# Repacking of the QKV projection columns into 512-wide units, with per-slot evacuation bookkeeping, per-pair attention anchors and a deferred row rsqrt

A Trainium2 kernel in Tile, reviewed for correctness before it was run.

## The reference

~~~python
import jax, jax.numpy as jnp
from jax import lax
import numpy as np
D_MODEL = 1024
BATCH = 1
SEQ = 512
DEPTH = 2
N_MIXERS = 3
HEAD_DIM = 64
EPS = 1e-6
NEG_INF = -1e30
A_HEADS = D_MODEL // HEAD_DIM
A_WINDOWS = (128, 512, 2048)
A_DILATIONS = (1, 4, 16)
A_GROUPS = len(A_WINDOWS)
ROPE_THETA = 500000.0
ROPE_DIMS = HEAD_DIM // 4
B_CONV_WIDTH = 3
C_Q_HEADS = D_MODEL // HEAD_DIM
C_KV_HEADS = 4
C_THETA = 10000.0
Q_BLOCK = 128
GRID_W = 64
D_FF = 4 * D_MODEL
N_A = len(range(0, DEPTH, N_MIXERS))
N_B = len(range(1, DEPTH, N_MIXERS))
N_C = len(range(2, DEPTH, N_MIXERS))
kernel_name = "hybrid_dilated_conv_axial_gqa_encoder"
def rms_norm(x, g):
    xf = x.astype(jnp.float32)
    y = xf * lax.rsqrt(jnp.mean(xf * xf, axis=-1, keepdims=True) + EPS)
    return (y * g.astype(jnp.float32)).astype(x.dtype)
def rope_angles(pos, dim, theta):
    inv = theta ** (-jnp.arange(0, dim, 2, dtype=jnp.float32) / dim)
    ang = pos.astype(jnp.float32)[:, None] * inv[None, :]
    return jnp.cos(ang), jnp.sin(ang)
def apply_rope(x, cos, sin):
    half = x.shape[-1] // 2
    xf = x.astype(jnp.float32)
    x1, x2 = xf[..., :half], xf[..., half:]
    c, s = cos[:, None, :], sin[:, None, :]
    return jnp.concatenate([x1 * c - x2 * s, x2 * c + x1 * s], axis=-1).astype(x.dtype)
def partial_rope(x, cos, sin):
    return jnp.concatenate([apply_rope(x[..., :ROPE_DIMS], cos, sin), x[..., ROPE_DIMS:]], axis=-1)
def dilated_group(q, k, v, dilation, radius):
    B, S, H, Dh = q.shape
    L = S // dilation
    nb = -(-L // radius)
    Lp = nb * radius
    def split(t):
        t = jnp.moveaxis(t.reshape(B, L, dilation, H, Dh), 2, 1)
        return jnp.pad(t, ((0, 0), (0, 0), (0, Lp - L), (0, 0), (0, 0)))
    def band(t):
        tp = jnp.pad(t, ((0, 0), (0, 0), (radius, radius), (0, 0), (0, 0)))
        tb = tp.reshape(B, dilation, nb + 2, radius, H, Dh)
        return jnp.concatenate([tb[:, :, :-2], tb[:, :, 1:-1], tb[:, :, 2:]], axis=3)
    qb = split(q).reshape(B, dilation, nb, radius, H, Dh)
    kb = band(split(k))
    vb = band(split(v))
    q_idx = jnp.arange(Lp).reshape(nb, radius)
    k_idx = jnp.arange(nb)[:, None] * radius - radius + jnp.arange(3 * radius)[None, :]
    mask = ((jnp.abs(q_idx[:, :, None] - k_idx[:, None, :]) <= radius)
            & (k_idx[:, None, :] >= 0) & (k_idx[:, None, :] < L))
    s = jnp.einsum('bdnqhe,bdnkhe->bdnqhk', qb, kb).astype(jnp.float32) * (HEAD_DIM ** -0.5)
    s = jnp.where(mask[None, None, :, :, None, :], s, NEG_INF)
    mx = jnp.max(s, axis=-1)
    p = jnp.exp(s - mx[..., None])
    den = jnp.sum(p, axis=-1)
    num = jnp.einsum('bdnqhk,bdnkhe->bdnqhe', p, vb.astype(jnp.float32))
    def unsplit(t):
        rest = t.shape[4:]
        t = t.reshape((B, dilation, Lp) + rest)[:, :, :L]
        return jnp.moveaxis(t, 1, 2).reshape((B, S) + rest)
    return unsplit(num), unsplit(den), unsplit(mx)
def mixer_a(h, w_qkv, q_gain, k_gain, w_o, cos, sin):
    B, S, _ = h.shape
    qkv = (h @ w_qkv).reshape(B, S, A_GROUPS, 3, A_HEADS, HEAD_DIM)
    nums, dens, mxs = [], [], []
    for g in range(A_GROUPS):
        dil = A_DILATIONS[g]
        radius = A_WINDOWS[g] // (2 * dil)
        q = partial_rope(rms_norm(qkv[:, :, g, 0], q_gain[g]), cos, sin)
        k = partial_rope(rms_norm(qkv[:, :, g, 1], k_gain[g]), cos, sin)
        v = qkv[:, :, g, 2]
        num, den, mx = dilated_group(q, k, v, dil, radius)
        nums.append(num); dens.append(den); mxs.append(mx)
    mx = jnp.stack(mxs, 0)
    wts = jnp.exp(mx - jnp.max(mx, axis=0, keepdims=True))
    num = jnp.sum(wts[..., None] * jnp.stack(nums, 0), axis=0)
    den = jnp.sum(wts * jnp.stack(dens, 0), axis=0)
    o = (num / den[..., None]).astype(h.dtype).reshape(B, S, D_MODEL)
    return o @ w_o
def mixer_b(h, w_in, conv_w, w_out):
    b_gate, c_gate, xt = jnp.split(h @ w_in, 3, axis=-1)
    u = c_gate * xt
    y = lax.conv_general_dilated(u, conv_w[:, None, :].astype(u.dtype), window_strides=(1,),
                                 padding=((1, 1),), dimension_numbers=('NWC', 'WIO', 'NWC'),
                                 feature_group_count=D_MODEL)
    return (b_gate * y) @ w_out
def axial_rope(x, cos_r, sin_r, cos_c, sin_c):
    half = HEAD_DIM // 2
    return jnp.concatenate([apply_rope(x[..., :half], cos_r, sin_r),
                            apply_rope(x[..., half:], cos_c, sin_c)], axis=-1)
def mixer_c(h, w_qkv, q_gain, k_gain, w_o):
    B, S, _ = h.shape
    rows = S // GRID_W
    row_id = jnp.repeat(jnp.arange(rows), GRID_W)
    col_id = jnp.tile(jnp.arange(GRID_W), rows)
    cos_r, sin_r = rope_angles(row_id, HEAD_DIM // 2, C_THETA)
    cos_c, sin_c = rope_angles(col_id, HEAD_DIM // 2, C_THETA)
    qkv = h @ w_qkv
    nq, nk = C_Q_HEADS * HEAD_DIM, C_KV_HEADS * HEAD_DIM
    q = qkv[..., :nq].reshape(B, S, C_Q_HEADS, HEAD_DIM)
    k = qkv[..., nq:nq + nk].reshape(B, S, C_KV_HEADS, HEAD_DIM)
    v = qkv[..., nq + nk:].reshape(B, S, C_KV_HEADS, HEAD_DIM)
    q = axial_rope(rms_norm(q, q_gain), cos_r, sin_r, cos_c, sin_c)
    k = axial_rope(rms_norm(k, k_gain), cos_r, sin_r, cos_c, sin_c)
    grp = C_Q_HEADS // C_KV_HEADS
    nblk = S // Q_BLOCK
    qb = jnp.moveaxis(q.reshape(B, nblk, Q_BLOCK, C_KV_HEADS, grp, HEAD_DIM), 1, 0)
    def attend(qblk):
        s = jnp.einsum('bqhgd,bkhd->bhgqk', qblk, k).astype(jnp.float32) * (HEAD_DIM ** -0.5)
        p = jax.nn.softmax(s, axis=-1)
        return jnp.einsum('bhgqk,bkhd->bqhgd', p.astype(v.dtype), v)
    o = lax.map(attend, qb)
    o = jnp.moveaxis(o, 0, 1).reshape(B, S, D_MODEL)
    return o @ w_o
def mlp_sq_relu(h, w1, w2):
    return jnp.square(jax.nn.relu(h @ w1)) @ w2
def setup_inputs(seed: int = 0) -> dict:
    key = jax.random.key(seed)
    ks = jax.random.split(key, 20)
    D, Dh = D_MODEL, HEAD_DIM
    nrm = lambda k, shape, fan_in: jax.random.normal(k, shape, jnp.float32) * (fan_in ** -0.5)
    gain = lambda k, shape: 1.0 + 0.02 * jax.random.normal(k, shape, jnp.float32)
    c_cols = (C_Q_HEADS + 2 * C_KV_HEADS) * Dh
    return {
        "x": jax.random.normal(ks[0], (BATCH, SEQ, D), jnp.float32),
        "norm1": gain(ks[1], (DEPTH, D)),
        "norm2": gain(ks[2], (DEPTH, D)),
        "a_wqkv": nrm(ks[3], (N_A, D, A_GROUPS * 3 * D), D),
        "a_q_gain": gain(ks[4], (N_A, A_GROUPS, Dh)),
        "a_k_gain": gain(ks[5], (N_A, A_GROUPS, Dh)),
        "a_wo": nrm(ks[6], (N_A, D, D), D),
        "b_win": nrm(ks[7], (N_B, D, 3 * D), D),
        "b_conv": nrm(ks[8], (N_B, B_CONV_WIDTH, D), B_CONV_WIDTH),
        "b_wout": nrm(ks[9], (N_B, D, D), D),
        "c_wqkv": nrm(ks[10], (N_C, D, c_cols), D),
        "c_q_gain": gain(ks[11], (N_C, Dh)),
        "c_k_gain": gain(ks[12], (N_C, Dh)),
        "c_wo": nrm(ks[13], (N_C, D, D), D),
        "mlp_w1": nrm(ks[14], (DEPTH, D, D_FF), D),
        "mlp_w2": nrm(ks[15], (DEPTH, D_FF, D), D_FF),
    }
def reference(x, norm1, norm2, a_wqkv, a_q_gain, a_k_gain, a_wo, b_win, b_conv, b_wout,
              c_wqkv, c_q_gain, c_k_gain, c_wo, mlp_w1, mlp_w2):
    S = x.shape[1]
    cos, sin = rope_angles(jnp.arange(S), ROPE_DIMS, ROPE_THETA)
    h = x
    for i in range(DEPTH):
        kind, j = i % N_MIXERS, i // N_MIXERS
        y = rms_norm(h, norm1[i])
        if kind == 0:
            y = mixer_a(y, a_wqkv[j], a_q_gain[j], a_k_gain[j], a_wo[j], cos, sin)
        elif kind == 1:
            y = mixer_b(y, b_win[j], b_conv[j], b_wout[j])
        else:
            y = mixer_c(y, c_wqkv[j], c_q_gain[j], c_k_gain[j], c_wo[j])
        h = h + y
        h = h + mlp_sq_relu(rms_norm(h, norm2[i]), mlp_w1[i], mlp_w2[i])
    return h
_drawn_inputs = setup_inputs
def setup_inputs(seed=0):
    import zlib
    import numpy as np
    out = dict(_drawn_inputs(seed))
    spreads = {}
    factors = {'norm1': 2.676, 'a_q_gain': 8.0, 'a_k_gain': 8.0, 'norm2': 3.435}
    for name, (base, spread) in spreads.items():
        noise = np.random.default_rng([zlib.crc32(name.encode()), seed]).standard_normal(out[name].shape)
        drawn = base * np.exp(spread * noise) if base else spread * noise
        out[name] = __import__('jax').numpy.asarray(drawn.astype(out[name].dtype))
    for name, factor in factors.items():
        out[name] = (out[name] * factor).astype(out[name].dtype)
    return out
~~~

## The kernel before

This version passed the check below.

Parts that the change does not touch are left out, as marked.

~~~python
import heapq
from contextlib import ExitStack
import numpy as np
import concourse.bass as bass
import concourse.tile as tile
from concourse import mybir
from concourse._compat import with_exitstack
from concourse.masks import make_identity
F32 = mybir.dt.float32
R32 = mybir.dt.float32r
I32 = mybir.dt.int32
AF = mybir.ActivationFunctionType
ALU = mybir.AluOpType
AX = mybir.AxisListType
PSUM = bass.MemoryType.PSUM
DRAM = bass.MemoryType.DRAM
S = 512
D = 1024
FF = 4096
KT = D // 128
EPS = 1e-6
BIG = 1e30
NPAIR = 8
_C2M = (np.arange(128) + 112) % 128
_KEYC = (32 * np.arange(4)[:, None] + 16 + 16 * (np.arange(128) // 64) + np.arange(128) % 16) % 128
_KEYR = np.arange(128) // 16 % 4
def _constants():
    c = np.arange(128)
    r = np.arange(4)
    t = 4 * _C2M[:, None] + r[None, :]
    inv = (500000.0 ** (-np.arange(0, 16, 2) / 16.0)).astype(np.float32)
    ang = (t.astype(np.float32)[..., None] * inv).astype(np.float32).astype(np.float64)
    cos, sin = np.cos(ang), np.sin(ang)
    rope = np.concatenate([cos, cos, sin, -sin], axis=-1).astype(np.float32)
    m0 = np.zeros((128, 3, 256), np.float32)
    p = np.arange(128)
    for n, b in enumerate((0, 1, 3)):
        tq = 4 * _C2M[32 * b + p % 32] + p // 32
        tk = np.concatenate([4 * _C2M[_KEYC[j]] + _KEYR for j in ((b - 1, b) if b else (0, 3))])
        m0[:, n] = np.where(np.abs(tq[:, None] - tk[None, :]) <= 64, 0.0, BIG)
    m12 = np.zeros((128, 2, 128), np.float32)
    dm = _C2M[:, None] - _C2M[None, :]
    m12[:, 0] = np.where(np.abs(dm) <= 64, 0.0, BIG)
    m12[:, 1] = np.where(dm % 4 == 0, 0.0, BIG)
    return {"rope": rope.reshape(128, 4, 32), "m0": m0, "m12": m12.reshape(128, 256)}
PLACES = [
    dict(sqA=0.52, rsA=0.95, mulA=2.62, dmA=0.05, TA=7.85, dT=0.25, sqB=2.45, rsB=0.95, mulB=3.45, dmB=0.1, TB=6.4, S0=2.85,
         dS=1.0, E0=3.75, X=5.5, lX=2.0, S12=8.1, dS12=0.3, E12=8.7, dE12=0.2, W=10.3, lW=0.35, lF=0.9, N0=11.65, N12=10.75,
         dN=0.04, P=12.45, dP=0.58, gP=0.5, lP=1.6, qA=0, qB=0, pA=0, pB=3, pN=2, vA=0, vB=0, xq=2.7, dxq=0.3, xs=5.35,
         lg=2.48, dlg=0.36, tb=4.6, dtb=0.15, gc=6.7),
    dict(sqA=0.02, rsA=0.87, mulA=1.79, dmA=0.28, TA=4.8, dT=0.19, sqB=0.17, rsB=0.8, mulB=1.07, dmB=0.12, TB=4.05, S0=0.45,
         dS=0.55, E0=1.1, X=3.1, lX=2.2, S12=6.5, dS12=0.24, E12=7.1, dE12=0.2, W=8.9, lW=0.35, lF=0.9, N0=10.25, N12=9.4,
         dN=0.04, P=10.9, dP=0.64, gP=0.9, lP=1.6, qA=0, qB=0, pA=0, pB=3, pN=2, vA=0, vB=12),
    dict(sqA=0.02, rsA=0.87, mulA=1.79, dmA=0.28, TA=4.8, dT=0.19, sqB=0.17, rsB=0.8, mulB=1.07, dmB=0.12, TB=4.05, S0=0.45,
         dS=0.55, E0=1.1, X=3.1, lX=2.8, S12=6.8, dS12=0.24, E12=7.4, dE12=0.2, W=9.2, lW=0.4, lF=1.0, N0=10.7, N12=9.75,
         dN=0.04, P=12.0, dP=0.5, gP=0.45, lP=1.2, qA=0, qB=0, pA=0, pB=3, pN=2, vA=0, vB=9),
]
@with_exitstack
def trunk_kernel(ctx, tc, x, norm1, norm2, wqkv, qgain, kgain, wo, win, conv, wout, w1, w2, c_rope, c_m0, c_m12, out):
    nc = tc.nc
    pe, act, dve, pool, sync = nc.tensor, nc.scalar, nc.vector, nc.gpsimd, nc.sync
    ctx.enter_context(tc.manual_schedule())
    def ptile(p, shape, dt, name, **kw):
        return p.tile(shape, dt, name=name, **kw)
    def f32(ap):
        return ap.bitcast(F32)
    blocks, loads = [], []
    tasks = []
    count, clock, now = [0], [0.0], [0.0]
    def at(pos, fn):
        count[0] += 1
        heapq.heappush(tasks, (pos, count[0], fn))
    def after(d, fn):
        at(now[0] + d, fn)
    const = ctx.enter_context(tc.tile_pool(name="const", bufs=1))
    wp = ctx.enter_context(tc.tile_pool(name="wp", bufs=1))
    dram = ctx.enter_context(tc.tile_pool(name="dram", bufs=1, space=DRAM))
    stacks = {}
    def open_pool(key, side="left", **kw):
        es = stacks.setdefault(key, ExitStack())
        return es.enter_context(tc.tile_pool(name=f"{key}{len(stacks)}", side=side, reuse_waits="tile", **kw))
    def close_pool(key):
        stacks.pop(key).close()
    def add_unit(cols, load, stat_mov, nb, alloc, width, done, begin=None, kblocks=((0, 1), (2, 3), (4, 5), (6, 7)), times=1):
        unit = {}
        ks = [k for b in kblocks for k in b]
        for i, blk in enumerate(kblocks):
            def emit(ws, blk=blk):
                if blk[0] == ks[0]:
                    if begin:
# ... lines 91 to 93 left out
                for n in range(nb):
                    for kt, (wh, wl) in zip(blk, ws):
                        prs = stat_mov(kt, wh, wl, n)
                        for q, (a, b) in enumerate(prs):
                            def mm(n=n, a=a, b=b, st=(kt == ks[0] and q == 0), sp=(kt == ks[-1] and q == len(prs) - 1)):
                                pe.matmul(unit["ps"][n][:, :width], a, b, start=st, stop=sp)
                                if sp:
                                    done(n, unit["ps"][n])
                            ops.append(mm)
                return ops
            size = len(blk) * nb * width * times / 2048.0
            blocks.append(dict(first=len(loads), n=len(blk), emit=emit, start=clock[0], size=size))
            clock[0] += size
            for kt in blk:
                loads.append((cols, lambda raw, kt=kt: load(raw, kt)))
    ident = ptile(const, [128, 128], F32, "ident")
    cols = ptile(const, [128, 64], F32, "cols")
    ones = ptile(const, [128, 128], R32, "ones")
    fold = ptile(const, [128, 32], F32, "fold")
    quad = ptile(const, [128, 4], F32, "quad")
    small = ptile(const, [128, 24], F32, "small")
    rcol, epsq, ss0 = (small[:, 4 * i:4 * i + 4] for i in range(3))
    G1, G2, CW, QG, KG = 0, 16, 32, 56, 59
    def rsqrt(y, v, ti, t):
        dve.tensor_scalar(out=ti.bitcast(I32), in0=v.bitcast(I32), scalar1=1, scalar2=None, op0=ALU.logical_shift_right)
        dve.tensor_scalar(out=y.bitcast(I32), in0=ti.bitcast(I32), scalar1=-1.0, scalar2=1597463007.0, op0=ALU.mult,
                          op1=ALU.add)
        for _ in range(3):
# ... lines 122 to 124 left out
    oTp = open_pool("oT", side="right", bufs=1)
    oT = [ptile(oTp, [128, S], F32, f"oT{p}") for p in range(NPAIR)]
    hgp = open_pool("hgA", side="right", bufs=1)
    hgA = [(ptile(hgp, [128, S], R32, f"hgh{k}"), ptile(hgp, [128, S], R32, f"hgl{k}")) for k in range(KT)]
    ab = open_pool("attn", bufs=1)
    tabA, tabB = (ptile(ab, [128, 2, 4, 3, 2, 16], F32, f"tab{i}") for i in "AB")
    msk0 = ptile(ab, [128, 3, 256], F32, "msk0")
    msk12 = ptile(ab, [128, 256], F32, "msk12")
    rawA = [ptile(ab, [128, 3, 128], F32, f"rawA{r}") for r in range(4)]
    rawB = [ptile(ab, [128, 3, 128], F32, f"rawB{r}") for r in range(4)]
    stA, stB = (ptile(ab, [128, 5, 24], F32, f"st{i}") for i in "AB")
    qk = {}
    for nm, w in (("q0", 512), ("k0", 512), ("q1", 512), ("q2", 512), ("k1", 1024), ("k2", 1024)):
        qk[nm] = (ptile(ab, [128, w], R32, nm + "h"), ptile(ab, [128, w], R32, nm + "l"))
    sm0 = ptile(ab, [128, 2, 4, 256], F32, "sm0")
    sm12 = ptile(ab, [128, 2, 4, 256], F32, "sm12")
# ... lines 141 to 144 left out
    xs = dram.tile([KT, 128, S], F32, name="xs")
    v0d = [dram.tile([4, 128, 2, 2, 64], F32, name=f"v0d{i}") for i in range(NPAIR)]
    xr = x[0].rearrange("(m r) d -> m r d", r=4)
    outr = out[0].rearrange("(m r) d -> m r d", r=4)
    wq5 = wqkv[0].rearrange("k (g w n) -> k g w n", g=3, w=3)
    xt = sm0.rearrange("p a b c -> p (a b) c").rearrange("p (h r) c -> p h r c", h=2)
    def xblk(r, kt):
# ... lines 152 to 154 left out
    def load_x(lo, hi):
        dst = xtile[lo // 512][:, :, lo % 512:lo % 512 + hi - lo]
        sync.dma_start(dst[16:128], xr[0:112, :, lo:hi])
        sync.dma_start(dst[0:16], xr[112:128, :, lo:hi])
    def setup():
        vec = ptile(ab, [16, 128], F32, "vec", tag="tmpO")
        act.dma_start(vec, norm1.rearrange("l (k c) -> (l k) c", c=128))
        load_x(0, 128)
        load_to(1)
# ... lines 164 to 170 left out
        make_identity(nc, ident)
        act.activation(small[:, 12:13], ident[:, 0:1], AF.Exp)
        warm = box["w"] = ptile(psT, [128, 512], F32, "st")
        for i in range(12):
            pe.transpose(warm[:, 128 * (i % 4):128 * (i % 4) + 128], ident, ident)
        pv = ptile(psT, [128, 512], F32, "st")
        pe.transpose(pv[:, :16], vec, ident[:16, :16])
        dve.tensor_copy(cols[:, :16], pv[:, :16])
    def perm_consts():
        v = ident.rearrange("p (a i) -> p a i", a=4)
        dve.tensor_reduce(fold, ident.rearrange("p (a i) -> p i a", a=4), op=ALU.add, axis=AX.X)
        dve.tensor_reduce(quad, v, op=ALU.add, axis=AX.X)
        mark("perm", 0)
    def load_gains(i):
        if i == 0:
# ... lines 186 to 188 left out
        gb, vec = box["gb"], box["v"]
        dst, src = ((gb[:, 0], qgain[0, :, 0:16].partition_broadcast(128)), (gb[:, 1], kgain[0, :, 0:16].partition_broadcast(128)),
                    (box["rope"], c_rope), (vec[40:43, 0:64], qgain[0]), (vec[40:43, 64:128], qgain[0]),
                    (vec[43:46, 0:64], kgain[0]), (vec[43:46, 64:128], kgain[0]),
                    (vec[0:16], norm2.rearrange("l (k c) -> (l k) c", c=128)),
                    (vec[16:40], conv[0].rearrange("w (k c) -> (w k) c", c=128)), (msk0, c_m0), (msk12, c_m12))[i]
        sync.dma_start(dst, src)
        mark("gains", 0)
    def tables(ty):
        need("gains", 0, 3)
        mark("tables", 0)
        gb, rope = box["gb"], box["rope"]
        dst, w = (tabA, ty) if ty < 3 else (tabB, ty - 3)
        g = gb[:, ty % 2, ty // 2]
        for h in range(2):
            dve.tensor_mul(dst[:, :, :, w, h], rope.rearrange("p r (s c) -> p s r c", s=2),
                           g[:, None, None, :].to_broadcast([128, 2, 4, 16]))
    def gain_cols():
        need("gains", 0, 9)
        mark("cols", 0)
        pv = ptile(psT, [128, 512], F32, "st")
        pe.transpose(pv[:, :46], box["v"][:46, :], ident[:46, :46])
        dve.tensor_copy(cols[:, 16:62], pv[:, :46])
        for b in (0, 64):
            dve.memset(cols[b:b + 16, QG:QG + 6], 1.0)
        dve.tensor_scalar_mul(cols[:, QG:QG + 3], cols[:, QG:QG + 3], -0.125)
    def zeros(nm, i):
        v = f32(qk[nm][i]).rearrange("p (r h c) -> p r h c", r=4, h=2)
        pool.memset(v[0:64, :, 1], 0.0)
        pool.memset(v[64:128, :, 0], 0.0)
    box = {}
    def x_squares(r, hf):
        sq = ptile(ab, [128, 512], F32, f"sqx{r}{hf}", tag="sq", bufs=2)
        act.activation(sq, xtile[hf][:, r], AF.Square, accum_out=mxs[:, hf, 0, r:r + 1])
        mark("squares", 0)
    def x_stats():
        need("squares", 0, 8)
        mark("stats", 0)
        dve.tensor_add(ss0, mxs[:, 0, 0, 0:4], mxs[:, 1, 0, 0:4])
        v, ti, t = (mxs[:, 0, 1 + i, 0:4] for i in range(3))
        dve.tensor_scalar(out=v, in0=ss0, scalar1=1.0 / D, scalar2=EPS, op0=ALU.mult, op1=ALU.add)
        dve.tensor_scalar_mul(epsq, v, EPS)
        rsqrt(rcol, v, ti, t)
    def split(hi, lo, src, scale=None, eng=None):
        if scale is None:
            act.copy(hi, src)
            (eng or dve).tensor_sub(lo, src, f32(hi))
        else:
            act.activation(hi, src, AF.Copy, scale=scale)
            dve.scalar_tensor_tensor(lo, src, scale, f32(hi), op0=ALU.mult, op1=ALU.subtract)
    def xT_fill(kt):
        ps = ptile(psT, [128, 512], F32, "st")
        for r in range(4):
            pe.transpose(ps[:, 128 * r:128 * r + 128], xblk(r, kt), ident)
        hi, lo = hgA[kt]
        g = cols[:, G1 + kt:G1 + kt + 1]
        act.activation(hi, ps, AF.Copy, scale=g)
        dve.tensor_copy(oT[kt], ps)
        dve.scalar_tensor_tensor(lo, ps, g, f32(hi), op0=ALU.mult, op1=ALU.subtract)
        if kt == 0:
            for i in range(8):
                pe.transpose(box["w"][:, 128 * (i % 4):128 * (i % 4) + 128], ident, ident)
    st = [dict() for _ in range(NPAIR)]
    def place(p):
        return PLACES[(p > 0) + (p == NPAIR - 1)]
    def evacA(p):
        def f(r, ps):
            need("TA", p - 1, 3)
            (dve.tensor_copy if place(p)["vA"] >> r & 1 else act.copy)(rawA[r].rearrange("p a b -> p (a b)"), ps[:, 0:384])
            mark("evA", p)
        return f
    def evacB(p):
        def f(r, ps):
            need("TB", p - 1, 3)
            (dve.tensor_copy if place(p)["vB"] >> r & 1 else act.copy)(rawB[r].rearrange("p a b -> p (a b)"), ps[:, 0:384])
            mark("evB", p)
        return f
    def evacV(p):
        def f(r, ps):
            if r == 0:
                need("stats", 0, 1)
                st[p]["v"] = ptile(vp, [128, 4, 3, 2, 2, 64], R32, "v")
            v = st[p]["v"][:, r].rearrange("p g h s d -> p (g h) s d")
            split(v[:, :, 0], v[:, :, 1], ps[:, 0:384].rearrange("p (a d) -> p a d", d=64), rcol[:, r:r + 1])
            mark("evV", p)
            if r == 3:
                after(0.4, move_v0)
        def move_v0():
            v0 = st[p]["v0"] = ptile(vp, [128, 4, 2, 128], R32, "v0")
            sync.dma_start(v0d[p].rearrange("r c h s d -> c r (h s d)"),
                           f32(st[p]["v"])[:, :, 0].rearrange("p r h s d -> p r (h s d)"))
            def read(j, a):
                c = (32 * j + 16 + 16 * a) % 128
                sync.dma_start(f32(v0)[64 * a:64 * a + 64, j].rearrange("p h c -> p (h c)"),
                               v0d[p][:, c:c + 16].rearrange("r c h s d -> r c (h s d)"))
                mark("v0", p)
            for j in range(4):
                for a in range(2):
                    after(1.2 + 0.35 * (2 * j + a), lambda j=j, a=a: read(j, a))
        return f
    def norm_sq(raw, stt, ng, r, on_pool):
        n = 64 * ng
        sq = ptile(ab, [128, 512], F32, "sqq", tag="sq", bufs=2)
        v = raw[r].rearrange("p a b -> p (a b)")
        if on_pool:
            pool.tensor_mul(sq[:, :n], v, v)
        else:
            act.activation(sq[:, :n], v, AF.Square)
        dve.tensor_reduce(stt[:, 0, ng * r:ng * r + ng], sq[:, :n].rearrange("p (a b) -> p a b", b=64), op=ALU.add, axis=AX.X)
    def norm_rs(stt, ng):
        dve.scalar_tensor_tensor(stt[:, 1].rearrange("p (r a) -> p r a", r=4), stt[:, 0].rearrange("p (r a) -> p r a", r=4),
                                 1.0 / 64, epsq[:, :, None].to_broadcast([128, 4, ng]), op0=ALU.mult, op1=ALU.add)
        rsqrt(stt[:, 2], stt[:, 1], stt[:, 3], stt[:, 4])
    def norm_mul(raw, stt, ng, tab, r, eng):
        v = raw[r].rearrange("p a (h d) -> p (a h) d", d=64)
        dve.tensor_mul(v, v, stt[:, 2, ng * r:ng * r + ng, None].to_broadcast([128, ng, 64]))
        rot = v[:, :, 0:16]
        of = "P" if eng is pool else ""
        t = ptile(ab, [128, 2, 8, 16], F32, "tmpR" + of, bufs=2)
        tb = tab.rearrange("p s r w h d -> p s r (w h) d")
        eng.tensor_mul(t[:, :, :ng], rot[:, None].to_broadcast([128, 2, ng, 16]), tb[:, :, r])
        t1, t2 = (t[:, i, :ng].rearrange("p n (a d) -> p n a d", a=2) for i in range(2))
        eng.tensor_add(rot.rearrange("p n (a d) -> p n a d", a=2), t1, t2[:, :, ::-1])
    def qk_fill(raw, w, nm, ty):
        ps = ptile(psT, [128, 512], F32, "st")
        for r in range(4):
            o = ps[:, 128 * r:128 * r + 128]
            if nm[1] == "0":
                n = 32 if nm[0] == "q" else 16
                o = ps.rearrange("p (b r c) -> p r b c", r=4, c=n)[:, r]
            pe.transpose(o, raw[r][:, w, :], ident)
        hi, lo = qk[nm]
        g = cols[:, QG + ty // 2 + 3 * (ty % 2):QG + ty // 2 + 3 * (ty % 2) + 1]
        if nm[0] == "q":
            parts = [(hi, lo, ps, g)]
        elif nm == "k0":
            parts = [(hi[:, d0:d0 + n], lo[:, d0:d0 + n], ps[:, s0:s0 + n], g) for d0, s0, n in ((0, 64, 448), (448, 0, 64))]
        else:
            parts = []
            for h in range(2):
                pp = slice(64 * h, 64 * h + 64)
                pv = ps[pp].rearrange("p (r c) -> p r c", r=4)
                parts.append(tuple(t[pp].rearrange("p (r h c) -> p r h c", r=4, h=2)[:, :, h] for t in (hi, lo)) + (pv, g[pp]))
        for h_, l_, v, sc in parts:
            act.activation(h_, v, AF.Copy, scale=sc)
        for h_, l_, v, sc in parts:
            dve.scalar_tensor_tensor(l_, v, sc, f32(h_), op0=ALU.mult, op1=ALU.subtract)
    def q0v(t, h, b):
# ... lines 337 to 341 left out
    def mx(i, n=1):
        return mxs[:, i // 8, i % 8:i % 8 + n].rearrange("p a b -> p (a b)")
    N0, D0, N0S, N12, D0S, D12, F0S, F12, NM, EX, F0 = 0, 1, 2, 3, 4, 5, 6, 7, 8, 9, 12
    def spread(src, n):
        t = ptile(ab, [128, 64], F32, "spread", bufs=2)[:, :4 * n]
        dve.tensor_mul(t.rearrange("p (b a j) -> p b a j", b=4, a=4),
                       src.rearrange("p (j b) -> p b j", b=4)[:, :, None, :].to_broadcast([128, 4, 4, n // 4]),
                       quad[:, None, :, None].to_broadcast([128, 4, 4, n // 4]))
        return t
    def swap(t, n):
        ps = ptile(psT, [128, 512], F32, "st")
        for b in range(4):
            pe.matmul(ps[32 * b:32 * b + 32, :n], fold, t[:, n * b:n * b + n], start=True, stop=True)
        return ps[:, :n].rearrange("p (a j) -> p j a", a=4)
    def S0(bp):
        ps = [ptile(psT, [128, 512], F32, "st") for _ in range(2)]
        (qh, ql), (kh, kl) = qk["q0"], qk["k0"]
        for b2 in range(2):
            b = 2 * bp + b2
            for q, (a, k) in enumerate(((qh, kh), (qh, kl), (ql, kh))):
                for h in range(2):
                    pe.matmul(ps[h][:, 256 * b2:256 * b2 + 256], q0v(a, h, b), k0v(k, h, b), start=(q == 0), stop=(q == 2))
# ... lines 364 to 369 left out
    def S12(r):
# ... lines 371 to 376 left out
        for h in range(2):
            c = slice(4 * h + r, 4 * h + r + 1)
            dve.tensor_tensor_reduce(out=sm12[:, h, r], in0=ps[:, 256 * h:256 * h + 256], in1=msk12, scale=1.0,
                                     scalar=3.0e38, op0=ALU.add, op1=ALU.min, accum_out=mx(N12)[:, c])
    def exps(g, h, b):
        t, m, d = ((sm0, N0, D0), (sm12, N12, D12))[g]
        c = slice(4 * h + b, 4 * h + b + 1)
        act.activation(t[:, h, b], t[:, h, b], AF.Exp, bias=mx(m)[:, c], scale=-1.0, accum_out=mx(d)[:, c])
    def pair_of(i):
        return mx(i, 2).rearrange("p (g n) -> p g n", g=2)
    def twice(ap):
        return ap[:, None, :].to_broadcast([128, 2, 8])
    def stats_over(p):
        ps = swap(st[p].pop("sp0"), 16)
        out = mx(N0S, 4).rearrange("p (q n) -> p q n", q=2)[:, :, 0:8].rearrange("p q (h a) -> p q h a", h=2)
        dve.tensor_copy(out, ps.rearrange("p (q h) a -> p q h a", q=2))
# ... lines 393 to 395 left out
    def weigh2():
        act.activation(mx(EX, 2), mx(EX, 2), AF.Exp)
    def weigh3(p):
        dve.tensor_mul(mx(D0S, 2), mx(EX, 2), mx(D0S, 2))
        dve.tensor_add(mx(NM), mx(D0S), mx(D12))
        dve.reciprocal(mx(NM), mx(NM))
        dve.tensor_mul(pair_of(F0S), pair_of(EX), twice(mx(NM)))
        st[p]["sp1"] = spread(mx(F0S), 8)
    def weights_back(p):
        ps = swap(st[p].pop("sp1"), 8)
        dve.tensor_copy(mx(F0).rearrange("p (h b) -> p h b", h=2), ps)
    def pnorm(g, h, b, on_pool):
# ... lines 408 to 411 left out
        else:
            dve.tensor_scalar_mul(t[:, h, b], t[:, h, b], r)
    def PT(p, h, i):
        ps = ptile(psT, [128, 512], F32, "st")
        for n in range(4):
            if i < 2:
                j = 2 * i + n // 2
                b, half = (((0, 0), (1, 0)), ((1, 1), (2, 0)), ((2, 1), (3, 0)), ((0, 1), (3, 1)))[j][n % 2]
                src = sm0[:, h, b, 128 * half:128 * half + 128]
            else:
                src = sm12[:, h, n, 128 * (i - 2):128 * (i - 2) + 128]
            pe.transpose(ps[:, 128 * n:128 * n + 128], src, ident)
        k = ptc[0] % 3
        ptc[0] += 1
        hi, lo = ptile(ab, [128, 512], R32, "pth", tag=f"pt{k}h"), ptile(ab, [128, 512], R32, "ptl", tag=f"pt{k}l")
        split(hi, lo, ps)
        st[p]["pt", h, i] = (hi, lo)
    ptc = [0]
    def PV(p, h, i, first, last):
        hi, lo = st[p].pop(("pt", h, i))
        if first:
            st[p]["o"] = ptile(psO, [128, 512], F32, "o")
        o = st[p]["o"]
        ops = []
        if i < 2:
            for j in (2 * i, 2 * i + 1):
                ov = o.rearrange("p (r b c) -> p b r c", r=4, c=32)
                ov = ov[:, j:j + 2] if j < 3 else ov[:, 0:4:3]
                ops += [(ov, st[p]["v0"][:, j, h], t[:, 256 * (j % 2):256 * (j % 2) + 256]) for t in (hi, lo)]
        else:
            v = st[p]["v"].rearrange("p r g h s d -> p r g h (s d)")
            for r in range(4):
                c = slice(128 * r, 128 * r + 128)
                vh, vl = v[:, r, i - 1, h, 0:64], v[:, r, i - 1, h, 64:128]
                ops += [(o[0:64, c], a, t[:, c]) for a, t in ((vh, hi), (vh, lo), (vl, hi))]
        for q, (out_, stat, mov) in enumerate(ops):
            pe.matmul(out_, stat, mov, start=first and q == 0, stop=last and q == len(ops) - 1, skip_group_check=True)
        if last:
            t1 = ptile(ab, [64, 512], F32, "tmpO")
            act.copy(t1, o[64:128])
            dve.tensor_add(oT[p][64 * h:64 * h + 64], o[0:64], t1)
    vp = open_pool("vp", bufs=2)
    def load_cols(*parts):
        def f(raw, kt):
            for fn, view in parts:
                sync.dma_start(view(raw), fn(slice(128 * kt, 128 * kt + 128)))
        return f
    def ld_qkv(p, *parts):
        def f(raw, kt):
            for at0, g, w in parts:
                src = wq5[128 * kt:128 * kt + 128, g, w, 128 * p:128 * p + 128]
                n = src.shape[1] if len(src.shape) == 3 else 1
                dst = raw[:, 128 * at0:128 * (at0 + n)]
                sync.dma_start(dst.rearrange("p (n c) -> p n c", n=n) if n > 1 else dst, src)
        return f
    def ps_g(n):
        return ptile(psG, [128, 512], F32, "g")
    def sm_stream(N):
        def f(kt, wh, wl, r):
            hh, hl = (t[:, 128 * r:128 * r + 128] for t in hgA[kt])
            return (hh, wh[:, :N]), (hh, wl[:, :N]), (hl, wh[:, :N])
        return f
    seen = {}
    def mark(name, p):
        seen[name, p] = seen.get((name, p), 0) + 1
    def need(name, p, n):
        assert p < 0 or seen.get((name, p), 0) >= n, f"{name} of pair {p}: {seen.get((name, p), 0)} of {n} issued"
    def attn_tasks(p, tA, tB, c):
        tS = tB
        def put(pos, name, fn, *needs):
            def go():
                for n in needs:
                    need(*n)
                fn()
                mark(name, p)
            at(pos, go)
        for r in range(4):
            put(tA + c["sqA"] + 0.25 * r, "sqA", lambda r=r: norm_sq(rawA, stA, 6, r, r < c["qA"]), ("evA", p, 4))
        put(tA + c["sqA"] + c["rsA"], "rsA", lambda: norm_rs(stA, 6), ("sqA", p, 4), ("stats", 0, 1))
        for r in range(4):
            put(tA + c["mulA"] + c["dmA"] * r, "mulA", lambda r=r: norm_mul(rawA, stA, 6, tabA, r, pool if r < c["pA"] else dve), ("rsA", p, 1), ("tables", 0, 6))
        for i, nm in enumerate(("q0", "k0", "q1")):
            put(tA + c["TA"] + c["dT"] * i, "TA", lambda i=i, nm=nm: qk_fill(rawA, i, nm, i), ("mulA", p, 4), ("cols", 0, 1),
                ("S0", p - 1, 2), ("S12", p - 1, 4))
        for r in range(4):
            put(tB + c["sqB"] + 0.25 * r, "sqB", lambda r=r: norm_sq(rawB, stB, 6, r, r < c["qB"]), ("evB", p, 4))
        put(tB + c["sqB"] + c["rsB"], "rsB", lambda: norm_rs(stB, 6), ("sqB", p, 4))
        for r in range(4):
            put(tB + c["mulB"] + c["dmB"] * r, "mulB", lambda r=r: norm_mul(rawB, stB, 6, tabB, r, pool if r < c["pB"] else dve), ("rsB", p, 1))
        for i, nm in enumerate(("k1", "q2", "k2")):
            put(tB + c["TB"] + c["dT"] * i, "TB", lambda i=i, nm=nm: qk_fill(rawB, i, nm, 3 + i), ("mulB", p, 4),
                ("S12", p - 1, 4))
        for i in range(2):
            put(tS + c["S0"] + c["dS"] * i, "S0", lambda i=i: S0(i), ("TA", p, 3), ("PT", p - 1, 8), ("gains", 0, 11))
            for n in range(4):
                put(tS + c["E0"] + c["dS"] * i + 0.15 * n, "E0", lambda i=i, n=n: exps(0, n // 2, 2 * i + n % 2), ("S0", p, i + 1))
        def sp0():
            st[p]["sp0"] = spread(mx(N0, 2), 16)
        put(tS + c["X"], "X1", sp0, ("E0", p, 8), ("perm", 0, 1))
        put(tS + c["X"] + c["lX"], "X2", lambda: stats_over(p), ("X1", p, 1), ("N0", p - 1, 8))
        for r in range(4):
            put(tS + c["S12"] + c["dS12"] * r, "S12", lambda r=r: S12(r), ("TB", p, 3), ("PT", p - 1, 8))
            for h in range(2):
                put(tS + c["E12"] + c["dE12"] * (2 * r + h), "E12", lambda h=h, r=r: exps(1, h, r), ("S12", p, r + 1))
        w = tS + c["W"]
        put(w, "W1", weigh1, ("E12", p, 8), ("X2", p, 1))
        put(w + 0.1, "W2", weigh2, ("W1", p, 1))
        put(w + c["lW"], "W3", lambda: weigh3(p), ("W2", p, 1))
        put(w + c["lW"] + c["lF"], "W4", lambda: weights_back(p), ("W3", p, 1))
        for n in range(8):
            put(tS + c["N12"] + c["dN"] * n, "N12", lambda n=n: pnorm(1, n // 4, n % 4, n % 4 >= c["pN"]), ("W3", p, 1))
            put(tS + c["N0"] + c["dN"] * n, "N0", lambda n=n: pnorm(0, n // 4, n % 4, n % 4 >= c["pN"]), ("W4", p, 1))
        for n, (h, i) in enumerate([(h, i) for h in range(2) for i in range(4)]):
            s = tS + c["P"] + c["dP"] * n + c["gP"] * (n > 3)
            put(s, "PT", lambda h=h, i=i: PT(p, h, i), ("N12" if i > 1 else "N0", p, 8))
            put(s + c["lP"], "PV", lambda h=h, i=i, n=n: PV(p, h, i, n % 4 == 0, n % 4 == 3), ("PT", p, n + 1), ("evV", p, 4),
                ("v0", p, 8))
    K1 = tuple((k,) for k in range(KT))
    K2 = tuple((k, k + 1) for k in range(0, KT, 2))
    c = PLACES[0]
    at(-1.0, setup)
    for kt in range(KT):
        at(0.75 * kt - 0.7 if kt else -0.95, lambda kt=kt: xT_fill(kt))
    for i in range(11):
        at(c["lg"] + c["dlg"] * i, lambda i=i: load_gains(i))
    for i in range(6):
        at(c["tb"] + c["dtb"] * i, lambda i=i: tables(i))
    at(c["gc"], gain_cols)
    for kt in range(KT):
        at(9.0 + 0.4 * kt, lambda kt=kt: sync.dma_start(xs[kt], oT[kt]))
    for i in range(4):
        at(1.0 + 0.75 * i, lambda i=i: zeros(("k1", "k2")[i // 2], i % 2))
    at(2.0, lambda: pool.memset(f32(ones), 1.0))
    at(2.0, perm_consts)
    for i in range(8):
        at(c["xq"] + c["dxq"] * i, lambda i=i: x_squares(i % 4, i // 4))
    at(c["xs"], x_stats)
    tA, tB = {}, {}
    for p in range(NPAIR):
        add_unit(384, ld_qkv(p, (0, 0, slice(0, 2)), (2, 1, 0)), sm_stream(384), 4, ps_g, 384, evacA(p),
                 kblocks=K1 if p == 0 else K2)
        tA[p] = clock[0]
        add_unit(384, ld_qkv(p, (0, 1, 1), (1, 2, slice(0, 2))), sm_stream(384), 4, ps_g, 384, evacB(p))
        tB[p] = clock[0]
        add_unit(384, ld_qkv(p, (0, slice(0, 3), 2)), sm_stream(384), 4, ps_g, 384, evacV(p))
    for p in range(NPAIR):
        attn_tasks(p, tA[p], tB[p], place(p))
    state = {}
    def open_trunk():
        hp = open_pool("trunk", bufs=1)
        state["hT"] = oT
        state["hg"] = [(ptile(hp, [128, S], R32, f"hgBh{k}"), ptile(hp, [128, S], R32, f"hgBl{k}")) for k in range(KT)]
        state["sqa"] = ptile(hp, [128, S], F32, "sqa")
        state["R"] = ptile(hp, [128, S], F32, "R")
        state["hp"] = hp
        state["tp"] = open_pool("trunk", bufs=2)
    def new_h(n, gcol):
        h = state["hT"][n]
        hi, lo = state["hg"][n]
        g = cols[:, gcol + n:gcol + n + 1]
        sq = ptile(state["tp"], [128, S], F32, "sqh")
        def squares():
            if n == 0:
                state["sq0"] = sq
            else:
                dve.tensor_add(state["sqa"], state["sq0"] if n == 1 else state["sqa"], sq)
        after(0.25, lambda: act.activation(hi, h, AF.Copy, scale=g))
        after(0.5, lambda: dve.scalar_tensor_tensor(lo, h, g, f32(hi), op0=ALU.mult, op1=ALU.subtract))
        after(0.6, lambda: act.activation(sq, h, AF.Square))
        after(0.9, squares)
    def sums(pool_fn):
        hi = ptile(state["tp"], [128, S], R32, "sgh", tag="sgh", bufs=1)
        lo = ptile(state["tp"], [128, S], R32, "sgl", tag="sgl", bufs=1)
        split(hi, lo, state["sqa"])
        def mmf():
            ps = pool_fn(0)
# ... lines 588 to 590 left out
            dve.tensor_scalar(out=v, in0=ps, scalar1=1.0 / D, scalar2=EPS, op0=ALU.mult, op1=ALU.add)
            rsqrt(state["R"], v, ptile(state["tp"], [128, S], F32, "zr"), ptile(state["tp"], [128, S], F32, "zz"))
        return mmf
    def add_sums(t0):
        box = {}
        at(t0 + 1.2, lambda: box.update(f=sums(ps_m)))
        at(t0 + 2.2, lambda: box["f"]())
    def ld_plain(w, c0, n=512):
        def f(raw, kt):
            sync.dma_start(raw[:, :n], w[128 * kt:128 * kt + 128, c0:c0 + n])
        return f
    def sm_T(acts):
# ... lines 603 to 609 left out
    def wo_done(n, ps):
        if n == 0:
            for k in ("vp", "attn"):
                close_pool(k)
            open_trunk()
# ... lines 615 to 628 left out
    def split_o(k):
        need("PV", k, 8)
        split(*hgA[k], oT[k])
    def x_back(k):
        sync.dma_start(oT[k], xs[k])
    for k in range(KT - 1):
        at(clock[0] + (-4.4, -4.0, -2.9, 0.9, 1.3, 1.7, 2.2)[k], lambda k=k: split_o(k))
        at(clock[0] + (8.0 + k if k < 4 else 2.4 + 0.4 * (k - 4)), lambda k=k: x_back(k))
    sm_o = sm_T(lambda kt: hgA[kt])
    add_unit(384, ld_plain(wo[0], 512, 384), sm_o, 3, ps_g, 512, wo_rest, kblocks=((0, 1), (2, 3), (4, 5), (6,)))
    add_unit(512, ld_plain(wo[0], 0), sm_o, 4, ps_g, 512, wo_done, kblocks=((0, 1), (2, 3), (4, 5), (6,), (7,)))
    at(clock[0] - 2.0, lambda: split_o(KT - 1))
    at(clock[0] - 0.3, lambda: x_back(KT - 1))
    add_unit(384, ld_plain(wo[0], 512, 384), sm_o, 3, ps_w1, 512, lambda n, ps: wo_done(4 + n, ps), kblocks=((7,),))
    def ld_four(raw, i):
        sync.dma_start(raw.rearrange("p (k n) -> p k n", k=4),
                       wo[0][512 * i:512 * i + 512, 896:1024].rearrange("(k p) n -> p k n", p=128))
# ... lines 646 to 764 left out
    def ld_conv(j):
        v = win[0].rearrange("k (s n) -> k s n", s=3)
        def f(raw, kt):
            ks = slice(128 * kt, 128 * kt + 128)
            rv = raw[:, 0:384].rearrange("p (s c) -> p s c", s=3)
# ... lines 770 to 793 left out
    NRAW, NW = 4, 6
# ... lines 795 to 829 left out
_INS = ["x", "norm1", "norm2", "a_wqkv", "a_q_gain", "a_k_gain", "a_wo", "b_win", "b_conv", "b_wout", "mlp_w1", "mlp_w2"]
def kernel(**inputs):
# ... lines 832 to 837 left out
    for name, a in given.items():
        arrays[f"in_{name}"] = a
        args.append(nc.dram_tensor(f"in_{name}", a.shape, mybir.dt.from_np(a.dtype), kind="ExternalInput").ap())
    out = nc.dram_tensor("out_0", (1, S, D), F32, kind="ExternalOutput").ap()
# ... lines 842 to 846 left out
~~~

## The change

The QKV stream for head pairs 0 to 4 is regrouped so that most units have a 512-column moving operand instead of 384, giving 21 units in place of 24. `evac_qkv` and `ld_qkv` take a list of (pair, part, slot) blocks and merge neighbours into runs. Attention tasks no longer hang off the unit boundaries but off an explicit `ANCHOR` time per pair, and V readiness is tracked per group. The rsqrt of the row statistics moves into `x_root`, because only the V evacuation needs `rcol`.

~~~diff
--- before.py
+++ after.py
@@ -43,19 +43,20 @@
     m12[:, 0] = np.where(np.abs(dm) <= 64, 0.0, BIG)
     m12[:, 1] = np.where(dm % 4 == 0, 0.0, BIG)
     return {"rope": rope.reshape(128, 4, 32), "m0": m0, "m12": m12.reshape(128, 256)}
 PLACES = [
-    dict(sqA=0.52, rsA=0.95, mulA=2.62, dmA=0.05, TA=7.85, dT=0.25, sqB=2.45, rsB=0.95, mulB=3.45, dmB=0.1, TB=6.4, S0=2.85,
+    dict(sqA=0.52, rsA=0.95, mulA=2.62, dmA=0.05, TA=7.6, dT=0.25, sqB=2.2, rsB=0.95, mulB=3.2, dmB=0.1, TB=6.2, S0=2.6,
          dS=1.0, E0=3.75, X=5.5, lX=2.0, S12=8.1, dS12=0.3, E12=8.7, dE12=0.2, W=10.3, lW=0.35, lF=0.9, N0=11.65, N12=10.75,
-         dN=0.04, P=12.45, dP=0.58, gP=0.5, lP=1.6, qA=0, qB=0, pA=0, pB=3, pN=2, vA=0, vB=0, xq=2.7, dxq=0.3, xs=5.35,
+         dN=0.04, P=12.45, dP=0.58, gP=0.5, lP=1.6, qA=0, qB=0, pA=0, pB=3, pN=2, vA=0, vB=0, xq=2.7, dxq=0.3, xs=5.35, xr=9.4,
          lg=2.48, dlg=0.36, tb=4.6, dtb=0.15, gc=6.7),
     dict(sqA=0.02, rsA=0.87, mulA=1.79, dmA=0.28, TA=4.8, dT=0.19, sqB=0.17, rsB=0.8, mulB=1.07, dmB=0.12, TB=4.05, S0=0.45,
          dS=0.55, E0=1.1, X=3.1, lX=2.2, S12=6.5, dS12=0.24, E12=7.1, dE12=0.2, W=8.9, lW=0.35, lF=0.9, N0=10.25, N12=9.4,
          dN=0.04, P=10.9, dP=0.64, gP=0.9, lP=1.6, qA=0, qB=0, pA=0, pB=3, pN=2, vA=0, vB=12),
     dict(sqA=0.02, rsA=0.87, mulA=1.79, dmA=0.28, TA=4.8, dT=0.19, sqB=0.17, rsB=0.8, mulB=1.07, dmB=0.12, TB=4.05, S0=0.45,
          dS=0.55, E0=1.1, X=3.1, lX=2.8, S12=6.8, dS12=0.24, E12=7.4, dE12=0.2, W=9.2, lW=0.4, lF=1.0, N0=10.7, N12=9.75,
          dN=0.04, P=12.0, dP=0.5, gP=0.45, lP=1.2, qA=0, qB=0, pA=0, pB=3, pN=2, vA=0, vB=9),
 ]
+ANCHOR = (12.0, 36.4, 53.5, 70.0, 86.0, 102.0, 120.0, 138.0)
 @with_exitstack
 def trunk_kernel(ctx, tc, x, norm1, norm2, wqkv, qgain, kgain, wo, win, conv, wout, w1, w2, c_rope, c_m0, c_m12, out):
     nc = tc.nc
     pe, act, dve, pool, sync = nc.tensor, nc.scalar, nc.vector, nc.gpsimd, nc.sync
@@ -224,12 +225,15 @@
     def x_stats():
         need("squares", 0, 8)
         mark("stats", 0)
         dve.tensor_add(ss0, mxs[:, 0, 0, 0:4], mxs[:, 1, 0, 0:4])
-        v, ti, t = (mxs[:, 0, 1 + i, 0:4] for i in range(3))
+        v = mxs[:, 0, 1, 0:4]
         dve.tensor_scalar(out=v, in0=ss0, scalar1=1.0 / D, scalar2=EPS, op0=ALU.mult, op1=ALU.add)
         dve.tensor_scalar_mul(epsq, v, EPS)
-        rsqrt(rcol, v, ti, t)
+    def x_root():
+        need("stats", 0, 1)
+        rsqrt(rcol, *(mxs[:, 0, 1 + i, 0:4] for i in range(3)))
+        mark("root", 0)
     def split(hi, lo, src, scale=None, eng=None):
         if scale is None:
             act.copy(hi, src)
             (eng or dve).tensor_sub(lo, src, f32(hi))
@@ -250,43 +254,52 @@
                 pe.transpose(box["w"][:, 128 * (i % 4):128 * (i % 4) + 128], ident, ident)
     st = [dict() for _ in range(NPAIR)]
     def place(p):
         return PLACES[(p > 0) + (p == NPAIR - 1)]
-    def evacA(p):
+    def evac_qkv(cols_):
+        runs = []
+        for i, (p, part, slot) in enumerate(cols_):
+            if runs and runs[-1][0] == (p, part) and runs[-1][2] + runs[-1][3] == slot:
+                runs[-1][3] += 1
+            else:
+                runs.append([(p, part), i, slot, 1])
+        runs.sort(key=lambda run: run[0][1])
+        mixed = len(runs) > 1
         def f(r, ps):
-            need("TA", p - 1, 3)
-            (dve.tensor_copy if place(p)["vA"] >> r & 1 else act.copy)(rawA[r].rearrange("p a b -> p (a b)"), ps[:, 0:384])
-            mark("evA", p)
+            for (p, part), i, slot, n in runs:
+                src = ps[:, 128 * i:128 * (i + n)]
+                if part == "V":
+                    evac_v(p, r, slot, n, src)
+                else:
+                    raw, name, bits = (rawA, "TA", "vA") if part == "A" else (rawB, "TB", "vB")
+                    need(name, p - 1, 3)
+                    (dve.tensor_copy if place(p)[bits] >> r & 1 and not mixed else act.copy)(
+                        raw[r][:, slot:slot + n].rearrange("p a b -> p (a b)"), src)
+                    for _ in range(n):
+                        mark("ev" + part, p)
         return f
-    def evacB(p):
-        def f(r, ps):
-            need("TB", p - 1, 3)
-            (dve.tensor_copy if place(p)["vB"] >> r & 1 else act.copy)(rawB[r].rearrange("p a b -> p (a b)"), ps[:, 0:384])
-            mark("evB", p)
-        return f
-    def evacV(p):
-        def f(r, ps):
-            if r == 0:
-                need("stats", 0, 1)
-                st[p]["v"] = ptile(vp, [128, 4, 3, 2, 2, 64], R32, "v")
-            v = st[p]["v"][:, r].rearrange("p g h s d -> p (g h) s d")
-            split(v[:, :, 0], v[:, :, 1], ps[:, 0:384].rearrange("p (a d) -> p a d", d=64), rcol[:, r:r + 1])
-            mark("evV", p)
-            if r == 3:
-                after(0.4, move_v0)
-        def move_v0():
-            v0 = st[p]["v0"] = ptile(vp, [128, 4, 2, 128], R32, "v0")
-            sync.dma_start(v0d[p].rearrange("r c h s d -> c r (h s d)"),
-                           f32(st[p]["v"])[:, :, 0].rearrange("p r h s d -> p r (h s d)"))
-            def read(j, a):
-                c = (32 * j + 16 + 16 * a) % 128
-                sync.dma_start(f32(v0)[64 * a:64 * a + 64, j].rearrange("p h c -> p (h c)"),
-                               v0d[p][:, c:c + 16].rearrange("r c h s d -> r c (h s d)"))
-                mark("v0", p)
-            for j in range(4):
-                for a in range(2):
-                    after(1.2 + 0.35 * (2 * j + a), lambda j=j, a=a: read(j, a))
-        return f
+    def evac_v(p, r, g0, n, src):
+        if r == 0 and "v" not in st[p]:
+            need("root", 0, 1)
+            st[p]["v"] = ptile(vp, [128, 4, 3, 2, 2, 64], R32, "v")
+        v = st[p]["v"][:, r, g0:g0 + n].rearrange("p g h s d -> p (g h) s d")
+        split(v[:, :, 0], v[:, :, 1], src.rearrange("p (a d) -> p a d", d=64), rcol[:, r:r + 1])
+        for g in range(g0, g0 + n):
+            mark(f"evV{g}", p)
+        if r == 3 and g0 == 0:
+            after(0.4, lambda: move_v0(p))
+    def move_v0(p):
+        v0 = st[p]["v0"] = ptile(vp, [128, 4, 2, 128], R32, "v0")
+        sync.dma_start(v0d[p].rearrange("r c h s d -> c r (h s d)"),
+                       f32(st[p]["v"])[:, :, 0].rearrange("p r h s d -> p r (h s d)"))
+        def read(j, a):
+            c = (32 * j + 16 + 16 * a) % 128
+            sync.dma_start(f32(v0)[64 * a:64 * a + 64, j].rearrange("p h c -> p (h c)"),
+                           v0d[p][:, c:c + 16].rearrange("r c h s d -> r c (h s d)"))
+            mark("v0", p)
+        for j in range(4):
+            for a in range(2):
+                after(1.2 + 0.35 * (2 * j + a), lambda j=j, a=a: read(j, a))
     def norm_sq(raw, stt, ng, r, on_pool):
         n = 64 * ng
         sq = ptile(ab, [128, 512], F32, "sqq", tag="sq", bufs=2)
         v = raw[r].rearrange("p a b -> p (a b)")
@@ -455,13 +468,25 @@
         def f(raw, kt):
             for fn, view in parts:
                 sync.dma_start(view(raw), fn(slice(128 * kt, 128 * kt + 128)))
         return f
-    def ld_qkv(p, *parts):
+    SLOTS = {"A": ((0, 0), (0, 1), (1, 0)), "B": ((1, 1), (2, 0), (2, 1)), "V": ((0, 2), (1, 2), (2, 2))}
+    def ld_qkv(cols_):
+        parts = []
+        for i, (p, part, slot) in enumerate(cols_):
+            g, w = SLOTS[part][slot]
+            q = parts[-1] if parts else None
+            if q and q[1] == p and q[4] == w and w == 2 and q[2] + q[3] == g and q[5] <= 1:
+                q[3] += 1
+            elif q and q[1] == p and q[2] == g and q[4] + q[5] == w and w < 2:
+                q[5] += 1
+            else:
+                parts.append([i, p, g, 1, w, 1])
         def f(raw, kt):
-            for at0, g, w in parts:
-                src = wq5[128 * kt:128 * kt + 128, g, w, 128 * p:128 * p + 128]
-                n = src.shape[1] if len(src.shape) == 3 else 1
+            for at0, p, g, ng, w, nw in parts:
+                gs, ws = (slice(g, g + ng), w) if ng > 1 else (g, slice(w, w + nw) if nw > 1 else w)
+                src = wq5[128 * kt:128 * kt + 128, gs, ws, 128 * p:128 * p + 128]
+                n = max(ng, nw)
                 dst = raw[:, 128 * at0:128 * (at0 + n)]
                 sync.dma_start(dst.rearrange("p (n c) -> p n c", n=n) if n > 1 else dst, src)
         return f
     def ps_g(n):
@@ -475,27 +500,26 @@
     def mark(name, p):
         seen[name, p] = seen.get((name, p), 0) + 1
     def need(name, p, n):
         assert p < 0 or seen.get((name, p), 0) >= n, f"{name} of pair {p}: {seen.get((name, p), 0)} of {n} issued"
-    def attn_tasks(p, tA, tB, c):
-        tS = tB
+    def attn_tasks(p, tA, tB, tS, c):
         def put(pos, name, fn, *needs):
             def go():
                 for n in needs:
                     need(*n)
                 fn()
                 mark(name, p)
             at(pos, go)
         for r in range(4):
-            put(tA + c["sqA"] + 0.25 * r, "sqA", lambda r=r: norm_sq(rawA, stA, 6, r, r < c["qA"]), ("evA", p, 4))
+            put(tA + c["sqA"] + 0.25 * r, "sqA", lambda r=r: norm_sq(rawA, stA, 6, r, r < c["qA"]), ("evA", p, 12))
         put(tA + c["sqA"] + c["rsA"], "rsA", lambda: norm_rs(stA, 6), ("sqA", p, 4), ("stats", 0, 1))
         for r in range(4):
             put(tA + c["mulA"] + c["dmA"] * r, "mulA", lambda r=r: norm_mul(rawA, stA, 6, tabA, r, pool if r < c["pA"] else dve), ("rsA", p, 1), ("tables", 0, 6))
         for i, nm in enumerate(("q0", "k0", "q1")):
             put(tA + c["TA"] + c["dT"] * i, "TA", lambda i=i, nm=nm: qk_fill(rawA, i, nm, i), ("mulA", p, 4), ("cols", 0, 1),
                 ("S0", p - 1, 2), ("S12", p - 1, 4))
         for r in range(4):
-            put(tB + c["sqB"] + 0.25 * r, "sqB", lambda r=r: norm_sq(rawB, stB, 6, r, r < c["qB"]), ("evB", p, 4))
+            put(tB + c["sqB"] + 0.25 * r, "sqB", lambda r=r: norm_sq(rawB, stB, 6, r, r < c["qB"]), ("evB", p, 12))
         put(tB + c["sqB"] + c["rsB"], "rsB", lambda: norm_rs(stB, 6), ("sqB", p, 4))
         for r in range(4):
             put(tB + c["mulB"] + c["dmB"] * r, "mulB", lambda r=r: norm_mul(rawB, stB, 6, tabB, r, pool if r < c["pB"] else dve), ("rsB", p, 1))
         for i, nm in enumerate(("k1", "q2", "k2")):
@@ -523,10 +547,10 @@
             put(tS + c["N0"] + c["dN"] * n, "N0", lambda n=n: pnorm(0, n // 4, n % 4, n % 4 >= c["pN"]), ("W4", p, 1))
         for n, (h, i) in enumerate([(h, i) for h in range(2) for i in range(4)]):
             s = tS + c["P"] + c["dP"] * n + c["gP"] * (n > 3)
             put(s, "PT", lambda h=h, i=i: PT(p, h, i), ("N12" if i > 1 else "N0", p, 8))
-            put(s + c["lP"], "PV", lambda h=h, i=i, n=n: PV(p, h, i, n % 4 == 0, n % 4 == 3), ("PT", p, n + 1), ("evV", p, 4),
-                ("v0", p, 8))
+            put(s + c["lP"], "PV", lambda h=h, i=i, n=n: PV(p, h, i, n % 4 == 0, n % 4 == 3), ("PT", p, n + 1),
+                (f"evV{max(i - 1, 0)}", p, 4), ("v0", p, 8))
     K1 = tuple((k,) for k in range(KT))
     K2 = tuple((k, k + 1) for k in range(0, KT, 2))
     c = PLACES[0]
     at(-1.0, setup)
@@ -545,18 +569,25 @@
     at(2.0, perm_consts)
     for i in range(8):
         at(c["xq"] + c["dxq"] * i, lambda i=i: x_squares(i % 4, i // 4))
     at(c["xs"], x_stats)
-    tA, tB = {}, {}
-    for p in range(NPAIR):
-        add_unit(384, ld_qkv(p, (0, 0, slice(0, 2)), (2, 1, 0)), sm_stream(384), 4, ps_g, 384, evacA(p),
-                 kblocks=K1 if p == 0 else K2)
-        tA[p] = clock[0]
-        add_unit(384, ld_qkv(p, (0, 1, 1), (1, 2, slice(0, 2))), sm_stream(384), 4, ps_g, 384, evacB(p))
-        tB[p] = clock[0]
-        add_unit(384, ld_qkv(p, (0, slice(0, 3), 2)), sm_stream(384), 4, ps_g, 384, evacV(p))
-    for p in range(NPAIR):
-        attn_tasks(p, tA[p], tB[p], place(p))
+    at(c["xr"], x_root)
+    def part(p, name, *slots):
+        return [(p, name, i) for i in slots or range(3)]
+    units = [part(0, "A"), part(0, "B"), part(0, "V") + part(1, "A", 2), part(1, "A", 0, 1) + part(1, "B", 1, 2),
+             part(1, "B", 0) + part(1, "V"), part(2, "A") + part(2, "B", 0), part(2, "B", 1, 2) + part(2, "V", 0, 1),
+             part(2, "V", 2) + part(3, "A"), part(3, "B") + part(3, "V", 0), part(4, "A") + part(3, "V", 1),
+             part(3, "V", 2) + part(4, "B"), part(4, "V")] + [part(p, name) for p in range(5, NPAIR) for name in "ABV"]
+    assert sorted(b for u in units for b in u) == [(p, name, i) for p in range(NPAIR) for name in "ABV" for i in range(3)]
+    ends = {}
+    for i, u in enumerate(units):
+        n = 128 * len(u)
+        add_unit(n, ld_qkv(u), sm_stream(n), 4, ps_g, n, evac_qkv(u), kblocks=K1 if i == 0 else K2)
+        for p, name, _ in u:
+            ends[p, name] = clock[0]
+    for p, tS in enumerate(ANCHOR):
+        assert ends[p, "B"] <= tS and ends[p, "A"] <= tS - 6.0
+        attn_tasks(p, tS - 6.0, tS, tS, place(p))
     state = {}
     def open_trunk():
         hp = open_pool("trunk", bufs=1)
         state["hT"] = oT
~~~

## The check

The check is the build for the chip, then a run in the instruction-level simulator with its race detector on. The run must end, and the outputs must be finite and agree with the reference within bounds. The ways it can end:

A. it passes
B. a data race: two accesses to the same memory (SBUF, PSUM or DRAM) that nothing orders, a PSUM bank conflict among them
C. a semaphore race: a wait that different increments can meet, or an increment or clear that is not ordered with a wait and can change what the wait sees
D. deadlock or hang: instructions wait on each other for ever, whether the build finds the cycle, the simulator stops, or the run times out
E. NaN or inf turns up in an output or on the way
F. wrong values: finite, but they differ from the reference by more than the check allows
G. a read of memory that was never written or still holds another tile's data, or an access out of bounds
H. the build refuses the kernel: no space, an operand or instruction that the hardware rules do not allow, or a check of the builder such as low-precision accumulation
I. the chip stops the program with an error

## The review, before the run

**Clock and anchors.** A unit costs width/64, so 6 or 8. Ends are 6, 12, 20, 28, 36, 44, 52, 60, 68, 76, 84, 90, then steps of 6 to 144. The total is the old 8·18 = 144, so positions in the tail (`split_o`, `x_back`) keep their meaning, and the last unit is still pair 7's V at width 384. All sizes are exact in binary. The anchor assert holds: pair 1 has A at 28 ≤ 30.4 and B at 36 ≤ 36.4. Pair 4 has 76 ≤ 80 and 84 ≤ 86. Pairs 5 to 7 meet it with equality. The `sorted(...)` coverage assert also holds.

**rawA/rawB overwritten early.** Slots of the next pair now land before its main unit. `need(name, p - 1, 3)` guards each write.
- Pair 0's TA is at 13.6–14.1 and (1,A,2) first evacuates near 18.5.
- Pair 1's TB ends at 40.83 and (2,B,0) evacuates near 42.5.
- Pair 2's TA ends at 52.68 against 58.5; pair 3's TB ends at 74.43 against 82.5.

`evA` and `evB` count slots, 4 rows × 3 = 12, matching `("evA", p, 12)` even when a part spans two units.

**sm0/sm12 reuse.** S0 of pair p needs eight PT of p-1. The tightest gap is 16: the last PT is at tS+16.28 and the next S0 at tS+16.45. That holds for 70→86 and 86→102. Pair 2→3 gives 69.78 against 70.45.

**V readiness.** `f"evV{max(i - 1, 0)}"` matches PV, which reads group i-1 for i ≥ 2 and `v0` otherwise. The doubtful case is pair 3, whose group 2 arrives with unit 10 at 84.0. PV i=3 is at 70+10.9+1.92+1.6 = 84.42, so it follows. Its group 1 arrives at 76, before 83.78. `move_v0` reads only group 0 and fires only on the run with `g0 == 0`. Pair 2's run (2,V,0,1) qualifies once. Pair 4's eight `v0` reads end near 94.05, before PV at 98.5.

**Two-slot `vp` tiles.** Pair 3's `v` is first written near 66.5; pair 1's last PV is at 54.28. Pair 4's is written near 88.9, pair 2's last PV at 71.38. No slot is claimed ahead of a later reader, so no slot cycle appears.

**PSUM bank order.** A mixed unit has several readers per bank. `runs.sort` puts A and B before V, and `not mixed` forces their copies onto ScalarE. The one VectorE read, `lo` in `split`, depends on `hi`, which is after every ScalarE read of that bank. Width 512 fp32 is exactly one 2 KiB bank, as the Trainium skill's PSUM page allows; each tile holds one accumulation group.

**Loads.** `ld_qkv` merges were walked unit by unit. (2,A)+(2,B,0) gives g0 w0:2 and g1 w0:2. V runs merge over g only, and `w < 2` stops a Q/K run from swallowing V. Column offsets equal the evacuation's `128 * i`. The wo unit already uses 512-column weights.

**x_root.** `v` stays in `mxs[:, 0, 1]` from 5.35 to 9.4. The next writers there are pair 0's exps at 15.75; S0 writes its neighbour row at 14.6. `norm_rs` needs only `epsq`, still made in `x_stats`. `rcol` is first read near 18.5, under `need("root", 0, 1)`.

**Pair 0 retiming.** TA 14.1 < S0 14.6; sqB 14.95 < rsB 15.15 < mulB 15.2; E0 17.2 < X1 17.5; TB 18.7 < S12 20.1. All are in order.

**pt tags and psO.** PT n+3 comes after PV n in every PLACES row (1.74 > 1.6, 1.92 > 1.6, 1.5 > 1.2). PV ranges of different pairs never overlap.

**Numerics.** Each output column has the same products in the same k order; only its place in a bank moves.

Least trusted: the 84.0 against 84.42 margin for pair 3's last V group, and the elided emission loop, which now sees 168 QKV loads in place of 192.

A 0.89, B 0.02, C 0.01, D 0.02, E 0.01, F 0.02, G 0.01, H 0.02, I 0.00

Forecast: A.

## The result

The version passed the check. It also gave the right result on a Trainium2 chip.

## Why

No run with a part left out is shown, so what follows is read from the code. The pass and the correct chip result agree with it.

**Raw tiles shared by neighbouring pairs.** Mixed units write slots of pair p+1 into `rawA` and `rawB` before that pair's main work. `need(name, p - 1, 3)` sits in front of every such copy.
- By nominal positions, pair 0's three TA fills end at 14.1, and slot (1,A,2) is first evacuated near 18.5.
- Pair 1's TB fills end at 40.83, against about 42.5 for (2,B,0).

A slot written before those fills would mix two head pairs. The guard makes that a failed build instead of a wrong value.

**Counting by slot.** `for _ in range(n): mark("ev" + part, p)` gives 4 rows × 3 slots, and the tasks ask for 12. The old threshold of 4 would have been met by pair 1's slot 2 alone, after the third unit. The order itself would still have come from `assert ends[p, "B"] <= tS and ends[p, "A"] <= tS - 6.0`, but for this pair the guard would have covered one slot of the three.

**Pair 3's V.** This pair's three groups arrive at 68, 76 and 84. PV asks for `f"evV{max(i - 1, 0)}"`, so each step checks that the group it reads has been issued.
- The step that reads group 2 is first placed at 70 + 10.9 + 1.92 + 1.6 = 84.42.
- With an anchor of 69.4 the assert on `ends` would still hold, but this step would move to 83.82. The `need` for `evV2` should then stop the build (not run).
- A single `evV` count of 4 would have been satisfied by group 0 alone, and such a slip could then have read parts of `v` never written.

**The deferred root.** `x_root` reads `mxs[:, 0, 1]` at 9.4. The same row is `mx(D0)`. The first `exps(0, 0, 0)` writes its column 0 at 15.75.
- Placed after that, the root would take a softmax sum as its input.
- `need("root", 0, 1)` first bites near 18.5, so it would not catch a position between the two. The chosen 9.4 is what keeps the value right.
- `norm_rs` does not need the root. It uses `epsq`, which stays in `x_stats`.

**One bank, two readers.** The bank of a mixed unit that holds V is read by ScalarE copies and by a VectorE subtraction. The Trainium skill's PSUM page says two engines on one bank and quadrant at once is an error, even when both only read.
- `runs.sort(key=lambda run: run[0][1])` puts A and B before V, and `not mixed` keeps their copies on ScalarE.
- The VectorE `lo` reads `hi`, which ScalarE writes after those copies. No unit has more than one V run, so no later ScalarE read of that bank follows.
- Tile also orders accesses to one bank of a tile, so an unsorted version might merely have been slower (not run).

**Columns.** `ld_qkv` and `evac_qkv` both place block i at column 128·i. In the unit (2,A)+(2,B,0), the load merges Q and K of group 1 across the two parts, while the evacuation splits them at column 384. Both give the same layout. The assert on `sorted(...)` shows that each block occurs once. Accumulation order over k is unchanged.

**Score tile reuse.** The last PT of pairs 1 to 6 is at tS + 16.28 and the next S0 at tS' + 0.45. Anchors 16 apart leave 0.17, and `("PT", p - 1, 8)` guards it.

**Not settled.** The loop that turns positions into instructions is left out, so real margins around 0.17 and 0.42 cannot be computed. Nothing shown gives the speed.

## On a chip

The check counts a PSUM bank conflict among its data races, and it reported none. On silicon two engines on one bank and quadrant at the same time are not arbitrated: the Trainium skill's PSUM page reports mostly wrong data for colliding reads and an error status. This version also gave the right result on a Trainium2 chip; that it stays right over many runs and other inputs rests on nothing shown.

## The review in hindsight

The forecast A was right. Two steps decided it. One was working out the unit ends (6, 12, 20, 28, 36 and so on) and comparing each guard with them. The other was the case of pair 3, "PV i=3 is at 70+10.9+1.92+1.6 = 84.42, so it follows", which is the tightest place created by the split V groups. The check that the next writers of row 1 of `mxs` come at 15.75 was also needed, because the `root` guard would not have caught an `x_root` placed between 15.75 and about 18.5.

Two statements are right but could say more. The review says "Pairs 5 to 7 meet it with equality"; pair 0 does so too (A at 6, B at 12, anchor 12). It also credits `w < 2` in `ld_qkv` with keeping V out of a Q/K run, but no unit in the list puts a V block directly after a K block of the same pair and group, so that test never turns a merge away here. Neither affects the conclusion.

## What to carry to other kernels

When work is regrouped so that one unit serves several consumers, recompute every readiness count in the new grain, and check that each consumer waits for the piece it reads. When a computation is moved later, list the next writer of every scratch row it still reads; a guard on its result does not protect its inputs. When several engines read one PSUM bank, find the data dependence or the semaphore that keeps them apart; issue order alone does not order two engines.
